# A change to a kernel

A Trainium2 kernel in Tile. Each change is traced through the code before it is run; then its result is given, and at the end why.

## The inputs

From the reference program:

~~~python
D_MODEL = 2048
BATCH = 1
SEQ = 256
DEPTH = 1
MIX_WIDTH = D_MODEL
ATTN_WIDTH = MIX_WIDTH // 2
CONV_WIDTH = MIX_WIDTH - ATTN_WIDTH
DIFF_HEAD_DIM = 64
DIFF_V_DIM = 2 * DIFF_HEAD_DIM
N_DIFF_HEADS = ATTN_WIDTH // DIFF_V_DIM
IN_COLS = 3 * ATTN_WIDTH + 2 * CONV_WIDTH
CONV_KERNEL = 31
D_FF = 5632
ROPE_THETA = 10000.0
Q_BLOCK = 128
RMS_EPS = 1e-6
LN_EPS = 1e-5
FFN_RESIDUAL_WEIGHT = 0.5
N_MOD = 9
POS_OFFSET_MAX = 1024
kernel_name = 'hybrid_diffattn_conformer_macaron_block'
_drawn_inputs = setup_inputs
def setup_inputs(seed: int = 0) -> dict:
    key = jax.random.key(seed)
    ks = jax.random.split(key, 32)
    f32 = jnp.float32
    D, F, L = D_MODEL, D_FF, DEPTH
    def nrm(k, shape, s):
        return jax.random.normal(k, shape, f32) * s
    gate_offset = jnp.repeat(jnp.tile(jnp.array([0.0, 0.0, 1.0], f32), 3), D)
    positions = (jnp.arange(SEQ, dtype=jnp.int32)[None, :]
                 + jax.random.randint(ks[2], (BATCH, 1), 0, POS_OFFSET_MAX, dtype=jnp.int32))
    return {
        'x': nrm(ks[0], (BATCH, SEQ, D), 1.0),
        'c': nrm(ks[1], (BATCH, D), 1.0),
        'positions': positions,
        'w_ada': nrm(ks[3], (L, D, N_MOD * D), 0.1 * D ** -0.5),
        'b_ada': nrm(ks[4], (L, N_MOD * D), 0.02) + gate_offset,
        'ffn1_norm': 1.0 + nrm(ks[5], (L, D), 0.02),
        'ffn1_w_gu': nrm(ks[6], (L, D, 2 * F), D ** -0.5),
        'ffn1_w_down': nrm(ks[7], (L, F, D), F ** -0.5),
        'mix_norm': 1.0 + nrm(ks[8], (L, D), 0.02),
        'w_in': nrm(ks[9], (L, D, IN_COLS), D ** -0.5),
        'q_norm': 1.0 + nrm(ks[10], (L, DIFF_HEAD_DIM), 0.02),
        'k_norm': 1.0 + nrm(ks[11], (L, DIFF_HEAD_DIM), 0.02),
        'lambda_q1': nrm(ks[12], (L, DIFF_HEAD_DIM), 0.1),
        'lambda_k1': nrm(ks[13], (L, DIFF_HEAD_DIM), 0.1),
        'lambda_q2': nrm(ks[14], (L, DIFF_HEAD_DIM), 0.1),
        'lambda_k2': nrm(ks[15], (L, DIFF_HEAD_DIM), 0.1),
        'subln': 1.0 + nrm(ks[16], (L, DIFF_V_DIM), 0.02),
        'conv_w': nrm(ks[17], (L, CONV_KERNEL, CONV_WIDTH), CONV_KERNEL ** -0.5),
        'conv_b': nrm(ks[18], (L, CONV_WIDTH), 0.02),
        'conv_ln_g': 1.0 + nrm(ks[19], (L, CONV_WIDTH), 0.02),
        'conv_ln_b': nrm(ks[20], (L, CONV_WIDTH), 0.02),
        'w_out': nrm(ks[21], (L, MIX_WIDTH, D), MIX_WIDTH ** -0.5),
        'ffn2_norm': 1.0 + nrm(ks[22], (L, D), 0.02),
        'ffn2_w_gu': nrm(ks[23], (L, D, 2 * F), D ** -0.5),
        'ffn2_w_down': nrm(ks[24], (L, F, D), F ** -0.5),
    }
def setup_inputs(seed=0):
    import zlib
    import numpy as np
    out = dict(_drawn_inputs(seed))
    spreads = {}
    factors = {'ffn1_norm': 5.569,
     'mix_norm': 3.45,
     'q_norm': 6.116,
     'k_norm': 6.576,
     'lambda_q2': 200.0,
     'subln': 155.055,
     'conv_b': 14.206,
     'conv_ln_g': 179.092,
     'conv_ln_b': 186.564,
     'ffn2_norm': 29.802,
     'lambda_q1': 3.284}
    for name, (base, spread) in spreads.items():
        noise = np.random.default_rng([zlib.crc32(name.encode()), seed]).standard_normal(out[name].shape)
        drawn = base * np.exp(spread * noise) if base else spread * noise
        out[name] = __import__('jax').numpy.asarray(drawn.astype(out[name].dtype))
    for name, factor in factors.items():
        out[name] = (out[name] * factor).astype(out[name].dtype)
    return out
~~~

## The kernel

This version passes the check below. Parts that the changes do not touch are left out, as marked.

~~~python
from collections import deque
from contextlib import ExitStack
import numpy as np
import concourse.bass as bass
import concourse.tile as tile
from concourse import mybir
from concourse._compat import with_exitstack
F32 = mybir.dt.float32
F32R = mybir.dt.float32r
BF16 = mybir.dt.bfloat16
I32 = mybir.dt.int32
AF = mybir.ActivationFunctionType
ALU = mybir.AluOpType
AX = mybir.AxisListType
P = 128
D = 2048
S = 256
NT = 2
KT = 16
F = 5632
NCH = 22
NFT = 44
# ... lines 23 to 28 stand in the diff
NEG = -1e30
_COLS = {}
def _cols():
    pos = 0
    for name, n in (("bada", 144), ("n1", 16), ("nm", 16), ("n2", 16), ("convw", 8 * CK), ("convb", 8),
                    ("lng", 8), ("lnb", 8), ("subln", 1), ("qn", DH), ("kn", DH), ("lam", 4 * DH),
                    ("inv", 32), ("ident", P), ("mask", P)):
        _COLS[name] = (pos, n)
        pos += n
    return pos
NCOLS = _cols()
@with_exitstack
def block_kernel(ctx: ExitStack, tc: tile.TileContext, x_in, c_in, pos_in, w_ada, small, w_gu1, w_dn1,
                 w_in, w_out, w_gu2, w_dn2, out):
    nc = tc.nc
    const = ctx.enter_context(tc.tile_pool(name="const", bufs=1))
    blkp = ctx.enter_context(tc.tile_pool(name="blkp", bufs=34))
    rawp = ctx.enter_context(tc.tile_pool(name="rawp", bufs=4))
    whp = ctx.enter_context(tc.tile_pool(name="whp", bufs=3))
    wlp = ctx.enter_context(tc.tile_pool(name="wlp", bufs=3))
    tmpp = ctx.enter_context(tc.tile_pool(name="tmpp", bufs=6))
    smp = ctx.enter_context(tc.tile_pool(name="smp", bufs=8))
    accp = ctx.enter_context(tc.tile_pool(name="accp", bufs=6, space=bass.MemoryType.PSUM))
    tpp = ctx.enter_context(tc.tile_pool(name="tpp", bufs=2, space=bass.MemoryType.PSUM))
    uid = [0]
    def nm(s):
        uid[0] += 1
        return f"{s}_{uid[0]}"
    def blk(shape, dtype=F32):
        return blkp.tile(shape, dtype, tag="blk", name=nm("blk"))
    def tmp(shape, dtype=F32):
        return tmpp.tile(shape, dtype, tag="tmp", name=nm("tmp"))
    def sm(shape, tag="sm"):
        return smp.tile(shape, F32, tag=tag, name=nm(tag))
    def acc_tile(shape=(P, 512)):
        return accp.tile(list(shape), F32, tag="acc", name=nm("acc"))
# ... lines 65 to 76 stand in the diff
    ident = col("ident")
    identb = const.tile([P, P], BF16, name="identb")
    nc.vector.tensor_copy(out=identb, in_=ident)
    maskb = const.tile([P, P], BF16, name="maskb")
    nc.vector.tensor_copy(out=maskb, in_=col("mask"))
    half = const.tile([P, 8], F32, name="half")
    nc.gpsimd.memset(half, -0.5)
    def rstd_of(ss, n, count, eps):
        nc.vector.tensor_scalar(out=ss, in0=ss, scalar1=1.0 / count, scalar2=eps, op0=ALU.mult, op1=ALU.add)
        nc.gpsimd.tensor_tensor(out=ss, in0=ss, in1=half[:, :n], op=ALU.pow)
    bg = deque()
    def fill(n):
        while n > 0 and bg:
            bg.popleft()()
            n -= 1
    def drain():
        while bg:
            bg.popleft()()
    ada_cols = {}
    def ada(j):
# ... lines 97 to 99 left out
        raw = rawp.tile([P, D], F32, tag="raw", name=nm("raw"))
        nc.sync.dma_start(out=raw, in_=w_ada[j])
        nc.vector.tensor_tensor_reduce(out=raw, in0=raw, in1=c_bc, scale=1.0, scalar=0.0, op0=ALU.mult,
                                       op1=ALU.add, accum_out=ada_cols[g][:, j % 8:j % 8 + 1])
        if j % 8 == 7:
            p0 = _COLS["bada"][0]
            nc.vector.tensor_add(out=ada_cols[g], in0=ada_cols[g], in1=cst[:, p0 + 8 * g:p0 + 8 * g + 8])
    ada_next = [0]
    credit = [0.0]
    def ada_until(j):
        while ada_next[0] < j:
            ada(ada_next[0])
            ada_next[0] += 1
    def ada_share(r, limit):
        credit[0] += r
        while credit[0] >= 1.0:
            credit[0] -= 1.0
            if ada_next[0] < limit:
                ada(ada_next[0])
                ada_next[0] += 1
    mods = {}
    def modulation(base, kb, norm):
        key = (base, kb)
        if key not in mods:
            a = ada_cols[(base + 8 * kb) // 8].rearrange("p (k two) -> p two k", two=2)
            G = const.tile([P, 4], F32, name=f"G{base}_{kb}")
            nc.vector.scalar_tensor_tensor(out=G, in0=a[:, 0, :], scalar=1.0, in1=col(norm)[:, 4 * kb:4 * kb + 4],
                                           op0=ALU.add, op1=ALU.mult)
            SH = const.tile([P, 4], F32, name=f"SH{base}_{kb}")
            nc.vector.tensor_copy(out=SH, in_=a[:, 1, :])
            mods[key] = (G, SH)
        return mods[key]
    def gate(base, scale):
        res = []
        for pr in range(2):
            b = blk([P, 2, 512])
            for i in range(2):
                n = 2 * pr + i
                tp = tp_tile((P, 4, P))
                for j in range(4):
                    g = base + 4 * n + j
                    nc.tensor.transpose(tp[:, j, :], ada_cols[g // 8][:, g % 8:g % 8 + 1].to_broadcast([P, P]), ident)
# ... lines 142 to 155 stand in the diff
    def mm3(acc, a, w, start, stop):
        ah, al = a
        wh, wl = w
# ... lines 159 to 226 stand in the diff
            tp = tp_tile((P, 2, S))
            for t in range(NT):
                nc.vector.tensor_add(out=p[:, t, :], in0=accs[t], in1=p[:, t, :])
                nc.scalar.activation(out=p[:, t, :256], in_=p[:, t, :256], func=AF.Silu)
                nc.vector.tensor_mul(out=p[:, t, 256:], in0=p[:, t, :256], in1=p[:, t, 256:])
                for i in range(2):
                    nc.tensor.transpose(tp[:, i, t * P:(t + 1) * P], p[:, t, 256 + i * P:256 + (i + 1) * P], ident)
            a = blk([P, 2, 2, S], F32R)
            split_from_psum(tp, a[:, 0], a[:, 1])
            aT[c] = a
        groups = [[0, 1, 2]] + [[c] for c in range(3, NCH)]
        pend = []
# ... lines 239 to 296 stand in the diff
    for t in range(NT):
        nc.vector.tensor_scalar(out=ang[:, t, :], in0=col("inv"), scalar1=pos_f[:, t:t + 1], scalar2=None,
                                op0=ALU.mult)
    trig = tmp([P, 2, NT, 32])
    two_pi = 2.0 * np.pi
    pieces, rest = [], two_pi
    for bits in (5, 13, 21):
        v = float(np.floor(rest * 2.0 ** bits) / 2.0 ** bits)
        pieces.append(v)
        rest -= v
    pieces.append(float(np.float32(rest)))
    magic = 1.5 * 2.0 ** 23
    for i, (quarter, shift) in enumerate(((0.25, np.pi / 2), (0.0, 0.0))):
        kq = tmp([P, NT, 32])
        nc.vector.tensor_scalar(out=kq, in0=ang, scalar1=1.0 / two_pi, scalar2=quarter, op0=ALU.mult, op1=ALU.add)
        nc.vector.tensor_scalar(out=kq, in0=kq, scalar1=magic, scalar2=None, op0=ALU.add)
        nc.vector.tensor_scalar(out=kq, in0=kq, scalar1=-magic, scalar2=None, op0=ALU.add)
        r = trig[:, i]
        src = ang
        for v in pieces:
            nc.vector.scalar_tensor_tensor(out=r, in0=kq, scalar=-v, in1=src, op0=ALU.mult, op1=ALU.add)
            src = r
        if shift:
            nc.vector.tensor_scalar(out=r, in0=r, scalar1=shift, scalar2=None, op0=ALU.add)
# ... lines 321 to 323 left out
    for name, sc in (("qn", 0.125), ("kn", 1.0)):
        g = col(name)
        gc = const.tile([P, NT, DH], F32, name=f"gc_{name}")
        gs = const.tile([P, NT, DH], F32, name=f"gs_{name}")
        for t in range(NT):
            for h2 in range(2):
                o = slice(32 * h2, 32 * h2 + 32)
                r = slice(32 - 32 * h2, 64 - 32 * h2)
                nc.vector.scalar_tensor_tensor(out=gc[:, t, o], in0=trig[:, 0, t, :], scalar=sc, in1=g[:, o],
                                               op0=ALU.mult, op1=ALU.mult)
                nc.vector.scalar_tensor_tensor(out=gs[:, t, o], in0=trig[:, 1, t, :], scalar=sc if h2 else -sc,
                                               in1=g[:, r], op0=ALU.mult, op1=ALU.mult)
        gcs[name] = (gc, gs)
    lam_p = col("lam")
    lsum = const.tile([P, 2], F32, name="lsum")
    for i in range(2):
        lt = tmp([P, DH])
        nc.vector.tensor_tensor_reduce(out=lt, in0=lam_p[:, 2 * i * DH:(2 * i + 1) * DH],
                                       in1=lam_p[:, (2 * i + 1) * DH:(2 * i + 2) * DH], scale=1.0, scalar=0.0,
                                       op0=ALU.mult, op1=ALU.add, accum_out=lsum[:, i:i + 1])
# ... lines 344 to 358 stand in the diff
        ct = 2 * cc + i
        y = ytile[ct // 4][:, ct % 4, :]
        p0 = _COLS["convw"][0] + ct * CK + j
        w = cst[:, p0:p0 + 1]
# ... lines 363 to 369 stand in the diff
        tp = tp_tile((P, 2, S))
        for t in range(NT):
            sg = tmp([P, 256])
            nc.scalar.activation(out=sg, in_=accs[t][:, 256:], func=AF.Sigmoid)
            u = tmp([P, 256])
            nc.vector.tensor_mul(out=u, in0=accs[t][:, :256], in1=sg)
            for i in range(2):
                nc.tensor.transpose(tp[:, i, t * P:(t + 1) * P], u[:, i * P:(i + 1) * P], ident)
        ub = blk([P, 2, S + CK - 1])
        nc.gpsimd.memset(ub[:, :, :CK - 1], 0.0)
        nc.scalar.copy(out=ub[:, :, CK - 1:], in_=tp)
        upad[cc] = ub
# ... lines 382 to 388 stand in the diff
            dst = blk([P, 4, S])
            qT[g] = dst
        else:
            dst = [blk([P, 4, S]) for _ in range(2)]
            nc.gpsimd.memset(dst[0][DH:, :, :], 0.0)
            nc.gpsimd.memset(dst[1][:DH, :, :], 0.0)
            kz[g] = dst
        for t in range(NT):
            a3 = accs[t].rearrange("p (h d) -> p h d", d=DH)
            sq = tmp([P, 8, DH])
            nc.scalar.activation(out=sq, in_=a3, func=AF.Square)
# ... lines 400 to 405 stand in the diff
            for h2 in range(2):
                o = slice(32 * h2, 32 * h2 + 32)
                r = slice(32 - 32 * h2, 64 - 32 * h2)
# ... lines 409 to 415 stand in the diff
                nc.tensor.transpose(tp[:, i, :], Af[:, i * P:(i + 1) * P], ident)
            ts = slice(t * P, (t + 1) * P)
            if name == "q":
                nc.scalar.copy(out=dst[:, :, ts], in_=tp)
            else:
                nc.scalar.copy(out=dst[0][:DH, :, ts], in_=tp[:DH])
                nc.scalar.copy(out=dst[1][DH:, :, ts], in_=tp[DH:])
    def v_chunk(g, accs):
        v = blk([P, NT, 512])
        for t in range(NT):
            nc.scalar.copy(out=v[:, t, :], in_=accs[t])
# ... lines 427 to 433 stand in the diff
            for kb in range(nk):
                o = sc[:, m, kb * P:(kb + 1) * P]
                nc.tensor.matmul(o, qT[g][:, hh_, qb * P:(qb + 1) * P], kz[g][m][:, hh_, kb * P:(kb + 1) * P],
                                 start=True, stop=kb != qb)
                if kb == qb:
# ... lines 439 to 460 stand in the diff
        for kb in range(nk):
            nc.tensor.matmul(av[:, hh_, :], aTs[:, kb, :], vv[g][:, kb, hh_ * P:(hh_ + 1) * P],
                             start=kb == 0, stop=kb == nk - 1)
        if hh_ == 3:
            sq = tmp([P, 4, P])
            nc.scalar.activation(out=sq, in_=av, func=AF.Square)
            rs = sm([P, 4], "rs4")
            nc.vector.tensor_reduce(out=rs, in_=sq, axis=AX.X, op=ALU.add)
            rstd_of(rs, 4, 2 * DH, RMS_EPS)
            on = tmp([P, 4, P])
            nc.vector.tensor_mul(out=on, in0=av, in1=rs.unsqueeze(2).to_broadcast([P, 4, P]))
            tp2 = tp_tile((P, 4, P))
            for i in range(4):
                nc.tensor.transpose(tp2[:, i, :], on[:, i, :], ident)
            if mh[g] is None:
                mh[g], ml[g] = blk([P, 4, S], F32R), blk([P, 4, S], F32R)
            ts = slice(qb * P, (qb + 1) * P)
            hi = mh[g][:, :, ts]
            nc.scalar.activation(out=hi, in_=tp2, func=AF.Identity, scale=sl)
# ... lines 480 to 490 stand in the diff
        for b in range(2):
            nc.vector.tensor_sub(out=ytile[b], in0=ytile[b], in1=mean.unsqueeze(1).to_broadcast([P, 4, S]))
# ... lines 493 to 504 stand in the diff
            for i in range(4):
                nc.scalar.activation(out=ytile[b][:, i, :], in_=ytile[b][:, i, :], func=AF.Silu,
                                     scale=cst[:, g0 + i:g0 + i + 1], bias=cst[:, b0 + i:b0 + i + 1])
# ... lines 508 to 586 stand in the diff
    g = {k: np.asarray(v) for k, v in inputs.items()}
    def cols(v, n):
        return v.reshape(n, P).T
    order = []
    for sh, sc, gt in ((0, 1, 2), (3, 4, 5), (6, 7, 8)):
        for k in range(KT):
            order += [(sc, k), (sh, k)]
        order += [(gt, k) for k in range(KT)]
    rows = [m * KT + k for m, k in order]
    w_ada = g["w_ada"][0].T.reshape(144, P, D)[rows]
    b_ada = g["b_ada"][0].reshape(144, P)[rows].T
    def rep(v):
        return np.broadcast_to(v.reshape(1, -1), (P, v.size))
    inv = (10000.0 ** (-np.arange(0, DH, 2, dtype=np.float64) / DH)).astype(np.float32)
    mask = np.where(np.arange(P)[None, :] <= np.arange(P)[:, None], 0.0, NEG).astype(np.float32)
    conv_w = g["conv_w"][0].T.reshape(8, P, CK).transpose(1, 0, 2).reshape(P, 8 * CK)
    parts = {
        "bada": b_ada, "n1": cols(g["ffn1_norm"][0], 16), "nm": cols(g["mix_norm"][0], 16),
        "n2": cols(g["ffn2_norm"][0], 16), "convw": conv_w, "convb": cols(g["conv_b"][0], 8),
        "lng": cols(g["conv_ln_g"][0], 8), "lnb": cols(g["conv_ln_b"][0], 8), "subln": cols(g["subln"][0], 1),
        "qn": rep(g["q_norm"][0]), "kn": rep(g["k_norm"][0]),
        "lam": rep(np.concatenate([g["lambda_q1"][0], g["lambda_k1"][0], g["lambda_q2"][0], g["lambda_k2"][0]])),
        "inv": rep(inv), "ident": np.eye(P, dtype=np.float32), "mask": mask,
    }
    small = np.concatenate([parts[n] for n in _COLS], axis=1)
    def tiles(w, cols_list):
        k = w.shape[0]
        w4 = w.reshape(k // 512, 4, P, -1)
        res = np.empty((len(cols_list), k // 512, P, 4, 512), w.dtype)
        for i, cl in enumerate(cols_list):
            o = 0
            for a, b in cl:
                res[i, :, :, :, o:o + b - a] = w4[..., a:b].transpose(0, 2, 1, 3)
                o += b - a
        return res.reshape(len(cols_list), k // 512, P, 2048)
    gu = [[(256 * c, 256 * c + 256), (F + 256 * c, F + 256 * c + 256)] for c in range(NCH)]
    dn = [[(512 * n, 512 * n + 512)] for n in range(4)]
    wi = [[(3072 + 256 * c, 3328 + 256 * c), (4096 + 256 * c, 4352 + 256 * c)] for c in range(4)]
# ... lines 625 to 631 stand in the diff
        "w_gu2": tiles(g["ffn2_w_gu"][0], gu), "w_dn2": tiles(g["ffn2_w_down"][0], dn),
    }
def kernel(**inputs):
    import concourse.bacc as bacc
    from concourse.bass_utils import run_bass_kernel_spmd
    nc = bacc.Bacc("TRN2", target_bir_lowering=False, num_devices=1, dynamic_dma_scratch_size=1024)
    arrays, args = {}, []
    for name, a in _layout(inputs).items():
        arrays[f"in_{name}_dram"] = a
        args.append(nc.dram_tensor(f"in_{name}_dram", a.shape, mybir.dt.from_np(a.dtype), kind="ExternalInput").ap())
    o = nc.dram_tensor("out_0_dram", (S, D), F32, kind="ExternalOutput").ap()
    with tile.TileContext(nc) as tc:
        block_kernel(tc, *args, o)
    r = run_bass_kernel_spmd(nc, [arrays], core_ids=[0])
    return r.results[0]["out_0_dram"].reshape(1, S, D)
~~~

## The check

Each version is built for the chip and then run in the instruction-level simulator with its race detector on. The run must end, and the outputs must be finite and agree with the reference within bounds. A version can fail by a data race, a semaphore race, a deadlock, NaN or inf, wrong values, a read of memory that it has not written, or a refusal by the build. The simulator fills memory that was never written with NaN and refuses most reads of bytes that still belong to an earlier tile. Tile gives a tile its slot at its first write; tiles of one tag take their slots in the order in which the code first writes them, while other ready work may be reordered; a deadlock over slots is found when the kernel is built. The race detector takes semaphore waits and drains, with what follows from them, as order. Queue order serves between TensorE's matmuls and transposes, except in the row-tile case below; on another engine it does not order a compute instruction's write after an earlier compute instruction's read, whatever the distance. It also counts as data races, when nothing orders them, two engines on one PSUM bank and 32-partition quadrant, reads included; two matmuls from different row tiles of one tiling mode into one bank and quadrant; and two Pool instructions in which different Q7 cores both read or both write the same 16 partitions, the cores being counted from each operand's start partition. A wait on an engine's compute instruction covers its earlier compute instructions. Most reads of SBUF or PSUM bytes last written under another tensor's name are refused, padding included.

## Change 1, to the kernel above

~~~diff
--- before.py
+++ after.py
@@ -23,6 +23,7 @@
 H = 8
 DH = 64
 CK = 31
+TAPS = 7
 RMS_EPS = 1e-6
 LN_EPS = 1e-5
 LAM_INIT = 0.8 - 0.6 * float(np.exp(-0.3 * 0))
@@ -65,12 +66,20 @@
     def tp_tile(shape=(P, 512)):
         return tpp.tile(list(shape), F32, tag="tp", name=nm("tp"))
     c_bc = const.tile([P, D], F32, name="c_bc")
-    nc.sync.dma_start(out=c_bc, in_=c_in.partition_broadcast(P))
+    c_row = [blk([1, 1024]) for _ in range(2)]
+    ones_r = tmp([1, P])
+    nc.gpsimd.memset(ones_r, 1.0)
+    for i in range(2):
+        nc.sync.dma_start(out=c_row[i], in_=c_in[:, i * 1024:(i + 1) * 1024])
+        for j in range(2):
+            pc = acc_tile()
+            nc.tensor.matmul(pc, ones_r, c_row[i][:, j * 512:(j + 1) * 512], start=True, stop=True)
+            o = (2 * i + j) * 512
+            nc.scalar.activation(out=c_bc[:, o:o + 512], in_=pc, func=AF.Silu)
     cst = const.tile([P, NCOLS], F32, name="cst")
     nc.scalar.dma_start(out=cst, in_=small)
     pos_i = const.tile([P, NT], I32, name="pos_i")
     nc.scalar.dma_start(out=pos_i, in_=pos_in)
-    nc.scalar.activation(out=c_bc, in_=c_bc, func=AF.Silu)
     def col(name):
         p0, n = _COLS[name]
         return cst[:, p0:p0 + n]
@@ -142,14 +151,14 @@
                 nc.scalar.mul(out=b[:, i, :], in_=tp.rearrange("p a b -> p (a b)"), mul=scale)
                 res.append(b[:, i, :])
         return res
-    def w_tile(src):
+    def w_tile(src, held=False):
         raw = rawp.tile([P, 4, 512], F32, tag="raw", name=nm("raw"))
         nc.sync.dma_start(out=raw, in_=src.rearrange("p (k n) -> p k n", k=4))
         parts = []
         for h in range(2):
-            hi = whp.tile([P, 2, 512], F32R, tag="whi", name=nm("whi"))
+            hi = blk([P, 2, 512], F32R) if held else whp.tile([P, 2, 512], F32R, tag="whi", name=nm("whi"))
             nc.scalar.copy(out=hi, in_=raw[:, 2 * h:2 * h + 2, :])
-            lo = wlp.tile([P, 2, 512], F32R, tag="wlo", name=nm("wlo"))
+            lo = blk([P, 2, 512], F32R) if held else wlp.tile([P, 2, 512], F32R, tag="wlo", name=nm("wlo"))
             nc.vector.tensor_sub(out=lo, in0=raw[:, 2 * h:2 * h + 2, :], in1=hi.bitcast(F32))
             parts.append((hi, lo))
         return lambda j: (parts[j // 2][0][:, j % 2, :], parts[j // 2][1][:, j % 2, :])
@@ -159,68 +168,90 @@
         nc.tensor.matmul(acc, ah, wh, start=start, stop=False)
         nc.tensor.matmul(acc, ah, wl, start=False, stop=False)
         nc.tensor.matmul(acc, al, wh, start=False, stop=stop)
-    def mm_tile(accs, w, act, k0, start, stop, tmajor=False):
-        order = [(t, j) for t in range(NT) for j in range(4)] if tmajor else \
-                [(t, j) for j in range(4) for t in range(NT)]
-        for t, j in order:
-            mm3(accs[t], act(k0 + j, t), w(j), start and j == 0, stop and j == 3)
+    def mm_tile(accs, w, act, k0, start, stop, ts=(0, 1)):
+        for j in range(4):
+            for t in ts:
+                mm3(accs[t], act(k0 + j, t), w(j), start and j == 0, stop and j == 3)
     def split_from_psum(tp, hi, lo):
         nc.scalar.copy(out=hi, in_=tp)
         nc.vector.tensor_sub(out=lo, in0=tp, in1=hi.bitcast(F32))
     x = []
-    ss = sm([P, NT, 4], "ss")
     def square_sum(n, t, dst):
         q = tmp([P, 512])
         nc.scalar.activation(out=q, in_=x[n][:, t, :], func=AF.Square, accum_out=dst[:, t, n:n + 1])
-    def norm_begin(ss_):
-        rs = []
-        for t in range(NT):
+    class Norm:
+        def __init__(self, base, norm, ss_):
+            self.base, self.norm, self.ss = base, norm, ss_
+            self.r = [None] * NT
+            self.hh, self.hl = [None] * 4, [None] * 4
+            self.done = set()
+        def rstd(self, t):
             r = sm([P, 1], "rstd")
-            nc.vector.tensor_reduce(out=r, in_=ss_[:, t, :], axis=AX.X, op=ALU.add)
+            nc.vector.tensor_reduce(out=r, in_=self.ss[:, t, :], axis=AX.X, op=ALU.add)
             rstd_of(r, 1, D, RMS_EPS)
-            rs.append(r)
-        hh = [blk([P, 4, S], F32R) for _ in range(4)]
-        hl = [blk([P, 4, S], F32R) for _ in range(4)]
-        return rs, hh, hl
-    def norm_piece(st, kb, base, norm, ts=(0, 1)):
-        rs, hh, hl = st
-        G, SH = modulation(base, kb, norm)
-        for t in ts:
+            self.r[t] = r
+        def piece(self, kb, t, fine=False):
+            if (kb, t) in self.done:
+                return
+            self.done.add((kb, t))
+            if self.r[t] is None:
+                self.rstd(t)
+            if self.hh[kb] is None:
+                self.hh[kb], self.hl[kb] = blk([P, 4, S], F32R), blk([P, 4, S], F32R)
+            G, SH = modulation(self.base, kb, self.norm)
             xn = tmp([P, 512])
-            nc.vector.tensor_scalar(out=xn, in0=x[kb][:, t, :], scalar1=rs[t], scalar2=None, op0=ALU.mult)
+            if fine:
+                nc.vector.tensor_scalar(out=xn, in0=x[kb][:, t, :], scalar1=self.r[t], scalar2=None, op0=ALU.mult)
+            else:
+                nc.scalar.activation(out=xn, in_=x[kb][:, t, :], func=AF.Copy, scale=self.r[t])
             tp = tp_tile((P, 4, P))
             for j in range(4):
                 nc.tensor.transpose(tp[:, j, :], xn[:, j * P:(j + 1) * P], ident)
             hf = tmp([P, 4, P])
+            hi = self.hh[kb][:, :, t * P:(t + 1) * P]
+            lo = self.hl[kb][:, :, t * P:(t + 1) * P]
             for j in range(4):
-                nc.vector.tensor_scalar(out=hf[:, j, :], in0=tp[:, j, :], scalar1=G[:, j:j + 1],
-                                        scalar2=SH[:, j:j + 1], op0=ALU.mult, op1=ALU.add)
-            hi = hh[kb][:, :, t * P:(t + 1) * P]
-            nc.scalar.copy(out=hi, in_=hf)
-            nc.vector.tensor_sub(out=hl[kb][:, :, t * P:(t + 1) * P], in0=hf, in1=hi.bitcast(F32))
-    def h_act(st):
-        _, hh, hl = st
-        return lambda k, t: (hh[k // 4][:, k % 4, t * P:(t + 1) * P], hl[k // 4][:, k % 4, t * P:(t + 1) * P])
-    def ffn(st, base, norm, w_gu, w_dn, gate_base, ada_a, ada_b, last):
-        nonlocal ss
-        act = h_act(st)
-        parts = []
-        for c in range(NCH):
+                if fine or j < 2:
+                    nc.vector.tensor_scalar(out=hf[:, j, :], in0=tp[:, j, :], scalar1=G[:, j:j + 1],
+                                            scalar2=SH[:, j:j + 1], op0=ALU.mult, op1=ALU.add)
+                else:
+                    nc.scalar.activation(out=hf[:, j, :], in_=tp[:, j, :], func=AF.Identity, scale=G[:, j:j + 1],
+                                         bias=SH[:, j:j + 1])
+                if fine:
+                    nc.scalar.copy(out=hi[:, j, :], in_=hf[:, j, :])
+                    nc.vector.tensor_sub(out=lo[:, j, :], in0=hf[:, j, :], in1=hi[:, j, :].bitcast(F32))
+            if not fine:
+                nc.scalar.copy(out=hi, in_=hf)
+                nc.vector.tensor_sub(out=lo, in0=hf, in1=hi.bitcast(F32))
+        def act(self, k, t):
+            sl_ = (slice(None), k % 4, slice(t * P, (t + 1) * P))
+            return self.hh[k // 4][sl_], self.hl[k // 4][sl_]
+    HOLD = 3
+    def ffn(st, w_gu, w_dn, gate_base, ada_a, ada_b, nxt):
+        base = st.base
+        act = st.act
+        parts = [None] * NCH
+        def stage_a(c, w, accs, ts):
+            mm_tile(accs, w, act, 0, True, True, ts)
+            if parts[c] is None:
+                parts[c] = blk([P, NT, 512])
+            for t in ts:
+                nc.scalar.copy(out=parts[c][:, t, :], in_=accs[t])
+        def pieces():
+            for kb in range(1, 4):
+                if ada_next[0] >= base + 8 * kb + 8:
+                    for t in range(NT):
+                        st.piece(kb, t)
+        first = [(c, w_tile(w_gu[c, 0], True), [acc_tile() for _ in range(NT)]) for c in range(HOLD)]
+        for t in range(NT):
+            for c, w, accs in first:
+                stage_a(c, w, accs, (t,))
+        ada_share(ada_a[0] * HOLD, ada_a[1])
+        for c in range(HOLD, NCH):
             w = w_tile(w_gu[c, 0])
-            accs = [acc_tile() for _ in range(NT)]
-            mm_tile(accs, w, act, 0, True, True)
-            p = blk([P, NT, 512])
-            nc.scalar.copy(out=p[:, 0, :], in_=accs[0])
-            nc.scalar.copy(out=p[:, 1, :], in_=accs[1])
-            parts.append(p)
+            stage_a(c, w, [acc_tile() for _ in range(NT)], (0, 1))
             ada_share(ada_a[0], ada_a[1])
-            for kb in range(1, 4):
-                if (base, kb) not in mods and ada_next[0] >= base + 8 * kb + 8:
-                    norm_piece(st, kb, base, norm)
-        ada_until(base + 32)
-        for kb in range(1, 4):
-            if (base, kb) not in mods:
-                norm_piece(st, kb, base, norm)
+            pieces()
         aT = [None] * NCH
         def finish(c, accs):
             p = parts[c]
@@ -239,58 +270,75 @@
         for g in groups:
             accs = {c: [acc_tile() for _ in range(NT)] for c in g}
             for pc in range(1, 4):
+                ada_until(base + 8 * pc + 8)
+                pieces()
                 for c in g:
                     w = w_tile(w_gu[c, pc])
                     mm_tile(accs[c], w, act, 4 * pc, pc == 1, pc == 3)
-                    ada_share(ada_b[0], ada_b[1])
+                    if len(g) > 1:
+                        ada_share(ada_a[0], ada_a[1])
+                        pieces()
+                    else:
+                        ada_share(ada_b[0], ada_b[1])
                     if pc == 1:
                         while pend:
                             finish(*pend.pop(0))
             for c in g:
                 pend.append((c, accs[c]))
-        last_pend = pend
         def a_act(k, t):
             a = aT[k // 2]
             return a[:, 0, k % 2, t * P:(t + 1) * P], a[:, 1, k % 2, t * P:(t + 1) * P]
-        nss = sm([P, NT, 4], "ss")
         gbc = None
-        def evac(n, accs):
-            for t in range(NT):
+        def evac(n, accs, ts=(0, 1)):
+            for t in ts:
                 m = tmp([P, 512])
                 nc.vector.tensor_mul(out=m, in0=accs[t], in1=gbc[n])
                 nc.vector.tensor_add(out=x[n][:, t, :], in0=x[n][:, t, :], in1=m)
-                if last:
+                if nxt is None:
                     nc.sync.dma_start(out=out[t * P:(t + 1) * P, n * 512:(n + 1) * 512], in_=x[n][:, t, :])
                 else:
-                    square_sum(n, t, nss)
+                    square_sum(n, t, nxt.ss)
         prev = None
         for n in range(4):
             accs = [acc_tile() for _ in range(NT)]
+            held = []
             for pc in range(11):
-                w = w_tile(w_dn[n, pc])
-                mm_tile(accs, w, a_act, 4 * pc, pc == 0, pc == 10, tmajor=(n == 3 and pc == 10))
+                hold = n == 3 and pc >= 11 - HOLD
+                w = w_tile(w_dn[n, pc], hold)
                 ada_share(ada_b[0], ada_b[1])
+                if hold:
+                    held.append((pc, w))
+                    continue
+                mm_tile(accs, w, a_act, 4 * pc, pc == 0, pc == 10)
                 if pc == 0:
-                    while last_pend:
-                        finish(*last_pend.pop(0))
+                    while pend:
+                        finish(*pend.pop(0))
                     if prev is not None:
                         evac(*prev)
                         prev = None
                 if n == 0 and pc == 2:
                     ada_until(gate_base + 16)
                     gbc = gate(gate_base, 0.5)
+            if held:
+                if nxt is not None:
+                    ada_until(nxt.base + 8)
+                for t in range(NT):
+                    for pc, w in held:
+                        mm_tile(accs, w, a_act, 4 * pc, pc == 0, pc == 10, (t,))
+                    evac(n, accs, (t,))
+                    if nxt is not None:
+                        nxt.piece(0, t, True)
             prev = (n, accs)
-        evac(*prev)
-        ss = nss
-    ada_until(2)
+    norm1 = Norm(0, "n1", sm([P, NT, 4], "ss"))
+    norm_m = Norm(48, "nm", sm([P, NT, 4], "ss"))
+    norm2 = Norm(96, "n2", sm([P, NT, 4], "ss"))
     for n in range(4):
         b = blk([P, NT, 512])
         nc.sync.dma_start(out=b, in_=x_in[:, n * 512:(n + 1) * 512].rearrange("(t p) n -> p t n", p=P))
         x.append(b)
+        for t in range(NT):
+            square_sum(n, t, norm1.ss)
     ada_until(8)
-    for n in range(4):
-        for t in range(NT):
-            square_sum(n, t, ss)
     pos_f = const.tile([P, NT], F32, name="pos_f")
     nc.vector.tensor_copy(out=pos_f, in_=pos_i)
     ang = const.tile([P, NT, 32], F32, name="ang")
@@ -344,15 +392,11 @@
     nlam = const.tile([P, 1], F32, name="nlam")
     sl = const.tile([P, 1], F32, name="sl")
     nc.vector.tensor_scalar(out=sl, in0=col("subln"), scalar1=1.0 - LAM_INIT, scalar2=None, op0=ALU.mult)
-    st = norm_begin(ss)
-    norm_piece(st, 0, 0, "n1")
-    ffn(st, 0, "n1", w_gu1, w_dn1, 32, (0.78, 32), (0.5, 96), False)
-    ada_until(96)
-    st = norm_begin(ss)
-    for kb in range(4):
-        norm_piece(st, kb, 48, "nm", (0,))
-        norm_piece(st, kb, 48, "nm", (1,))
-    act = h_act(st)
+    for t in range(NT):
+        norm1.piece(0, t, True)
+    ffn(norm1, w_gu1, w_dn1, 32, (0.78, 32), (0.72, 104), norm_m)
+    st = norm_m
+    act = st.act
     upad = [None] * 4
     ytile = [blk([P, 4, S]) for _ in range(2)]
     def conv_tap(cc, i, j):
@@ -363,7 +407,7 @@
         u = upad[cc][:, i, j:j + S]
         if j == 0:
             b0 = _COLS["convb"][0] + ct
-            nc.vector.tensor_scalar(out=y, in0=u, scalar1=w, scalar2=cst[:, b0:b0 + 1], op0=ALU.mult, op1=ALU.add)
+            nc.scalar.activation(out=y, in_=u, func=AF.Identity, scale=w, bias=cst[:, b0:b0 + 1])
         else:
             nc.vector.scalar_tensor_tensor(out=y, in0=u, scalar=w, in1=y, op0=ALU.mult, op1=ALU.add)
     def conv_chunk(cc, accs):
@@ -382,7 +426,7 @@
         for j in range(CK):
             for i in range(2):
                 bg.append(lambda i=i, j=j: conv_tap(cc, i, j))
-    qT, kz, vv = {}, {}, {}
+    qT, kz, vv, rq_of = {}, {}, {}, {}
     def qk_chunk(name, g, accs):
         gc, gs = gcs["qn" if name == "q" else "kn"]
         if name == "q":
@@ -400,6 +444,8 @@
             rs = sm([P, 8], "rs8")
             nc.vector.tensor_reduce(out=rs, in_=sq, axis=AX.X, op=ALU.add)
             rstd_of(rs, 8, DH, RMS_EPS)
+            if name == "q":
+                rq_of[g, t] = rs
             A = tmp([P, 8, DH])
             nc.vector.tensor_mul(out=A, in0=a3, in1=gc[:, t, :].unsqueeze(1).to_broadcast([P, 8, DH]))
             B = tmp([P, 8, DH])
@@ -409,7 +455,8 @@
                 nc.vector.tensor_mul(out=B[:, :, o], in0=a3[:, :, r],
                                      in1=gs[:, t, o].unsqueeze(1).to_broadcast([P, 8, 32]))
             nc.vector.tensor_add(out=A, in0=A, in1=B)
-            nc.vector.tensor_mul(out=A, in0=A, in1=rs.unsqueeze(2).to_broadcast([P, 8, DH]))
+            if name == "k":
+                nc.vector.tensor_mul(out=A, in0=A, in1=rs.unsqueeze(2).to_broadcast([P, 8, DH]))
             tp = tp_tile((P, 4, P))
             Af = A.rearrange("p h d -> p (h d)")
             for i in range(4):
@@ -427,7 +474,8 @@
         vv[g] = v
     mh, ml = [None] * 4, [None] * 4
     avs = {}
-    def attn_unit(g, qb, hh_):
+    aTs_of = {}
+    def attn_probs(g, qb, hh_):
         nk = qb + 1
         sc = acc_tile((P, 2, S))
         for m in range(2):
@@ -439,22 +487,27 @@
                     nc.tensor.matmul(o, identb, maskb, start=False, stop=True)
         nmax = sm([P, 2], "nmax")
         nc.vector.tensor_reduce(out=nmax, in_=sc[:, :, :nk * P], axis=AX.X, op=ALU.max, negate=True)
+        rq = rq_of[g, qb][:, 2 * hh_:2 * hh_ + 2]
+        nc.vector.tensor_mul(out=nmax, in0=nmax, in1=rq)
         pr = tmp([P, 2, S])
         sums = sm([P, 2], "sums")
         for m in range(2):
             nc.scalar.activation(out=pr[:, m, :nk * P], in_=sc[:, m, :nk * P], func=AF.Exp, bias=nmax[:, m:m + 1],
-                                 scale=1.0, accum_out=sums[:, m:m + 1])
+                                 scale=rq[:, m:m + 1], accum_out=sums[:, m:m + 1])
         nc.vector.reciprocal(out=sums, in_=sums)
         nc.vector.tensor_mul(out=sums[:, 1:2], in0=sums[:, 1:2], in1=nlam)
-        nc.vector.tensor_scalar(out=pr[:, 1, :nk * P], in0=pr[:, 1, :nk * P], scalar1=sums[:, 1:2], scalar2=None,
-                                op0=ALU.mult)
+        nc.scalar.activation(out=pr[:, 1, :nk * P], in_=pr[:, 1, :nk * P], func=AF.Copy, scale=sums[:, 1:2])
         nc.vector.scalar_tensor_tensor(out=pr[:, 0, :nk * P], in0=pr[:, 0, :nk * P], scalar=sums[:, 0:1],
                                        in1=pr[:, 1, :nk * P], op0=ALU.mult, op1=ALU.add)
         tp = tp_tile((P, 2, P))
         for kb in range(nk):
             nc.tensor.transpose(tp[:, kb, :], pr[:, 0, kb * P:(kb + 1) * P], ident)
-        aTs = tmp([P, 2, P])
-        nc.scalar.copy(out=aTs[:, :nk, :], in_=tp[:, :nk, :])
+        if hh_ == 0:
+            aTs_of[g, qb] = blk([P, 4, 2, P])
+        nc.scalar.copy(out=aTs_of[g, qb][:, hh_, :nk, :], in_=tp[:, :nk, :])
+    def attn_av(g, qb, hh_):
+        nk = qb + 1
+        aTs = aTs_of[g, qb][:, hh_]
         if hh_ == 0:
             avs[(g, qb)] = acc_tile((P, 4, P))
         av = avs[(g, qb)]
@@ -480,11 +533,9 @@
             nc.vector.scalar_tensor_tensor(out=ml[g][:, :, ts], in0=tp2, scalar=sl, in1=hi.bitcast(F32),
                                            op0=ALU.mult, op1=ALU.subtract)
     def conv_ln():
-        mean = acc_tile((P, S))
+        mean = tp_tile((P, S))
         ones = tmp([P, P])
         nc.gpsimd.memset(ones, 1.0 / 1024.0)
-        hs = tmp([P, S])
-        nc.gpsimd.memset(hs, -0.5)
         for ct in range(8):
             nc.tensor.matmul(mean, ones, ytile[ct // 4][:, ct % 4, :], start=ct == 0, stop=ct == 7)
         sqs = []
@@ -493,12 +544,17 @@
             q = blk([P, 4, S])
             nc.scalar.activation(out=q, in_=ytile[b], func=AF.Square)
             sqs.append(q)
-        var = acc_tile((P, S))
-        for ct in range(8):
-            nc.tensor.matmul(var, ones, sqs[ct // 4][:, ct % 4, :], start=ct == 0, stop=ct == 7)
-        rs = tmp([P, S])
-        nc.vector.tensor_scalar(out=rs, in0=var, scalar1=LN_EPS, scalar2=None, op0=ALU.add)
-        nc.gpsimd.tensor_tensor(out=rs, in0=rs, in1=hs, op=ALU.pow)
+        var = tp_tile((P, NT))
+        for t in range(NT):
+            for ct in range(8):
+                nc.tensor.matmul(var[:, t:t + 1], sqs[ct // 4][:, ct % 4, t * P:(t + 1) * P], ones[:, :1],
+                                 start=ct == 0, stop=ct == 7)
+        rv = sm([P, NT], "rv")
+        nc.vector.tensor_scalar(out=rv, in0=var, scalar1=LN_EPS, scalar2=None, op0=ALU.add)
+        nc.gpsimd.tensor_tensor(out=rv, in0=rv, in1=half[:, :NT], op=ALU.pow)
+        rs = tp_tile((P, S))
+        for t in range(NT):
+            nc.tensor.transpose(rs[:, t * P:(t + 1) * P], rv[:, t:t + 1].to_broadcast([P, P]), ident)
         for b in range(2):
             nc.vector.tensor_mul(out=ytile[b], in0=ytile[b], in1=rs.unsqueeze(1).to_broadcast([P, 4, S]))
             g0, b0 = _COLS["lng"][0] + 4 * b, _COLS["lnb"][0] + 4 * b
@@ -508,79 +564,95 @@
             mh[2 + b], ml[2 + b] = blk([P, 4, S], F32R), blk([P, 4, S], F32R)
             nc.scalar.copy(out=mh[2 + b], in_=ytile[b])
             nc.vector.tensor_sub(out=ml[2 + b], in0=ytile[b], in1=mh[2 + b].bitcast(F32))
-    pend = []
+    kinds = [("q", 0), ("k", 0), ("q", 1), ("k", 1), ("v", 0), ("v", 1)]
+    probs, avq = deque(), deque()
     def finish_mix(ci, accs):
         if ci < 4:
             conv_chunk(ci, accs)
+            return
+        kind, g = kinds[ci - 4]
+        if kind == "v":
+            v_chunk(g, accs)
+            avq.extend((g, qb, h_) for qb in range(2) for h_ in range(4))
         else:
-            kind, g = "qkv"[(ci - 4) % 3], (ci - 4) // 3
-            if kind == "v":
-                v_chunk(g, accs)
+            qk_chunk(kind, g, accs)
+            if kind == "k":
+                probs.extend((g, qb, h_) for qb in range(2) for h_ in range(4))
+    pend = []
+    for ci in range(10):
+        accs = [acc_tile() for _ in range(NT)]
+        held = []
+        for pc in range(4):
+            hold = ci == 0 and pc < HOLD
+            for t in range(NT):
+                st.piece(pc, t) if not hold else None
+            w = w_tile(w_in[ci, pc], hold)
+            if hold:
+                held.append((pc, w))
+                if pc < HOLD - 1:
+                    continue
+                for t in range(NT):
+                    for p_, w_ in held:
+                        st.piece(p_, t)
+                        mm_tile(accs, w_, act, 4 * p_, p_ == 0, p_ == 3, (t,))
             else:
-                qk_chunk(kind, g, accs)
-    units = deque()
-    def lam_now():
-        nc.scalar.activation(out=lsum, in_=lsum, func=AF.Exp)
-        nc.vector.tensor_sub(out=nlam, in0=lsum[:, 1:2], in1=lsum[:, 0:1])
-        nc.vector.tensor_scalar(out=nlam, in0=nlam, scalar1=-LAM_INIT, scalar2=None, op0=ALU.add)
-    for g in [[0, 1], [2], [3]] + [[c] for c in range(4, 10)]:
-        accs = {c: [acc_tile() for _ in range(NT)] for c in g}
-        for pc in range(4):
-            for c in g:
-                w = w_tile(w_in[c, pc])
-                mm_tile(accs[c], w, act, 4 * pc, pc == 0, pc == 3)
-                if pc == 0:
-                    while pend:
-                        finish_mix(*pend.pop(0))
-                    if c == 7:
-                        lam_now()
-                        for qb in range(2):
-                            for hh_ in range(4):
-                                units.append((0, qb, hh_))
-                fill(6)
-                if units:
-                    attn_unit(*units.popleft())
-        for c in g:
-            pend.append((c, accs[c]))
-    while units:
-        attn_unit(*units.popleft())
+                mm_tile(accs, w, act, 4 * pc, pc == 0, pc == 3)
+            if pc == 0:
+                while pend:
+                    finish_mix(*pend.pop(0))
+            fill(TAPS)
+            if probs:
+                attn_probs(*probs.popleft())
+            if avq:
+                attn_av(*avq.popleft())
+        if ci == 7:
+            nc.scalar.activation(out=lsum, in_=lsum, func=AF.Exp)
+            nc.vector.tensor_sub(out=nlam, in0=lsum[:, 1:2], in1=lsum[:, 0:1])
+            nc.vector.tensor_scalar(out=nlam, in0=nlam, scalar1=-LAM_INIT, scalar2=None, op0=ALU.add)
+        pend.append((ci, accs))
+    gbc = gate(80, 1.0)
     while pend:
         finish_mix(*pend.pop(0))
-    drain()
-    conv_ln()
-    for qb in range(2):
-        for hh_ in range(4):
-            attn_unit(1, qb, hh_)
-    gbc = gate(80, 1.0)
+    while probs:
+        attn_probs(*probs.popleft())
+    while avq:
+        attn_av(*avq.popleft())
     def m_act(k, t):
         return mh[k // 4][:, k % 4, t * P:(t + 1) * P], ml[k // 4][:, k % 4, t * P:(t + 1) * P]
-    nss = sm([P, NT, 4], "ss")
-    def evac_out(n, accs):
-        for t in range(NT):
+    def evac_out(n, accs, ts=(0, 1)):
+        for t in ts:
             m = tmp([P, 512])
             nc.vector.tensor_mul(out=m, in0=accs[t], in1=gbc[n])
             nc.vector.tensor_add(out=x[n][:, t, :], in0=x[n][:, t, :], in1=m)
-            square_sum(n, t, nss)
-    prev = []
-    for g in ([0, 1], [2], [3]):
-        accs = {n: [acc_tile() for _ in range(NT)] for n in g}
-        order = (0, 2, 3, 1)
-        for i, pc in enumerate(order):
-            for n in g:
-                w = w_tile(w_out[n, pc])
-                mm_tile(accs[n], w, m_act, 4 * pc, i == 0, i == 3, tmajor=(n == 3 and i == 3))
-                if i == 0:
-                    while prev:
-                        evac_out(*prev.pop(0))
-        for n in g:
-            prev.append((n, accs[n]))
-    while prev:
-        evac_out(*prev.pop(0))
-    ss = nss
+            square_sum(n, t, norm2.ss)
     ada_until(104)
-    st = norm_begin(ss)
-    norm_piece(st, 0, 96, "n2")
-    ffn(st, 96, "n2", w_gu2, w_dn2, 128, (0.78, 128), (0.5, 144), True)
+    accs = {}
+    for pc in range(4):
+        if pc == 2:
+            drain()
+            conv_ln()
+        for n in range(3):
+            if pc == 0:
+                accs[n] = [acc_tile() for _ in range(NT)]
+            w = w_tile(w_out[n, pc])
+            mm_tile(accs[n], w, m_act, 4 * pc, pc == 0, pc == 3)
+            fill(TAPS)
+    last = [acc_tile() for _ in range(NT)]
+    held = []
+    for pc in range(4):
+        w = w_tile(w_out[3, pc], pc > 0)
+        if pc == 0:
+            mm_tile(last, w, m_act, 0, True, False)
+            for n in range(3):
+                evac_out(n, accs[n])
+        else:
+            held.append((pc, w))
+    for t in range(NT):
+        for pc, w in held:
+            mm_tile(last, w, m_act, 4 * pc, False, pc == 3, (t,))
+        evac_out(3, last, (t,))
+        norm2.piece(0, t, True)
+    ffn(norm2, w_gu2, w_dn2, 128, (0.78, 128), (0.5, 144), None)
 def _f(a):
     return np.ascontiguousarray(a)
 def _layout(inputs):
@@ -625,7 +697,7 @@
     for hg in range(2):
         wi += [[(1024 * m + 512 * hg, 1024 * m + 512 * hg + 512)] for m in range(3)]
     return {
-        "x": _f(g["x"][0]), "c": _f(g["c"][0]), "positions": _f(g["positions"][0].reshape(NT, P).T),
+        "x": _f(g["x"][0]), "c": _f(g["c"]), "positions": _f(g["positions"][0].reshape(NT, P).T),
         "w_ada": _f(w_ada), "small": _f(small),
         "w_gu1": tiles(g["ffn1_w_gu"][0], gu), "w_dn1": tiles(g["ffn1_w_down"][0], dn),
         "w_in": tiles(g["w_in"][0], wi), "w_out": tiles(g["w_out"][0], dn),
~~~

### Trace

1. Hunks in order.
 - `TAPS = 7` is new.
 - `c_bc` now comes from `c_row` (tag blk, `[1,1024]`), `ones_r` (tag tmp), four `pc` accumulators and a Silu per 512 columns.
 - `w_tile` gains `held`, which draws hi/lo from blk instead of whi/wlo.
 - `mm_tile` takes `ts`. The `Norm` class replaces `norm_begin`/`norm_piece`/`h_act`, with some work moved to the scalar engine.
 - `ffn` holds three weight tiles at its start and for the last three `pc` of `n == 3`.
 - Three `ss` tiles are made up front, and the norm1 square sums move into the x loop.
 - The first conv tap becomes an activation.
 - `rq_of` keeps q's rstd, and q is no longer scaled in `A`.
 - Attention splits into `attn_probs` and `attn_av`, with `aTs_of` in blk.
 - `conv_ln` moves its PSUM to tag tp, with a transposed variance.
 - The mix loop is reordered with `kinds`, `probs` and `avq`. `lam_now` is inlined under `if ci == 7`.
 - w_out accumulates three column groups together, then the fourth. `_layout` gives `c` as `[1,2048]`.

2. `c_bc`. Each matmul has K=1, M=128, N=512: one PSUM bank, start and stop both true. `c_in[:, i*1024:(i+1)*1024]` matches the new `[1,2048]`. For i=0,1 and j=0,1, o = 0, 512, 1024, 1536, so all 2048 columns are written. `ones_r` is set on its single partition. Sound.

3. blk count in `ffn` (34 slots). Start: x 4, first h pair 2, held 3×4 = 12, parts 3: 21. The held tiles then go; parts reach 22, h 8, x 4: exactly 34. Does `a` in `finish` need a 35th slot? Its first write follows the transposes that are the last reads of `parts[c]`, so one slot frees first. At the end of n=3, pc 0..7 have consumed aT[0..15]; x 4 + gate 2 + aT 6 + held 12 + next h pair 2 = 26. It fits.

4. acc slots (6). The three held chunks take exactly six. In w_out, `accs` for n=0..2 holds six, and `last` is first written before `evac_out` stands in the code. Can evac run first? It reads finished `accs` and uses vector and scalar only, depending on nothing from `last`; ready work may be reordered ahead of the slot wait. The cycle does not form.

5. `conv_ln`. mean, var and rs share two tp slots; mean's last read is the `tensor_sub` before the squares that feed var, so rs can take mean's slot. The var group for t=0 is stopped before t=1's start. The Trainium skill's PSUM page says `first_mm` clears bits in the bank, not data, so column 0 survives. `rv` is `[P,2]` in SBUF for the Pool pow, which is legal. Each broadcast transpose turns a token column into a row on every partition, as `rs` needs.

6. q scaling. Head 2·hh+m of `rq_of[g, qb]` matches `qT[g][:, hh_]` with `kz[g][m]`, and rstd is positive, so max·rq is the max of the scaled scores. rs8 tiles: q0 2, k0 2, q1 2, k1 2, making 8 in 8 slots. Consistent.

7. Mix loop order. `kinds` gives ci=4 q0, 5 k0, 6 q1, 7 k1, 8 v0, 9 v1. `pend.append((ci, accs))` is at the end of each ci; `finish_mix` runs in the next ci at `pc == 0`.
 - ci=5, pc=0: finishes ci=4 (q0); probs is empty.
 - ci=6, pc=0: finishes ci=5 (k0). `if kind == "k": probs.extend(...)` queues eight units for g=0. Right after, in the same trip, `if probs: attn_probs(*probs.popleft())` runs (0,0,0).
 - ci=6, pc=1..3: (0,0,1) to (0,0,3). ci=7, pc=0..3: (0,1,0) to (0,1,3).
 - ci=8 and 9: the g=1 units. ci=9: av units of g=0, whose `aTs_of` exist by then.

8. What does `attn_probs` read that is made elsewhere? `qT`, `kz` and `rq_of` for g=0 are written in the finishes of ci=4 and 5. It also has `nc.vector.tensor_mul(out=sums[:, 1:2], in0=sums[:, 1:2], in1=nlam)`. Who writes `nlam`?
 - `nlam = const.tile([P, 1], F32, name="nlam")` only declares it; the lines after it write `sl`.
 - The writers are `nc.vector.tensor_sub(out=nlam, ...)` and the `tensor_scalar` after it, under `if ci == 7:`, indented outside the `pc` loop. They are traced after all four trips of ci=7.

9. So all eight g=0 units, from ci=6 pc=0 through ci=7 pc=3, read `nlam` before any write. Could scheduling move the write ahead? Dependencies come from access history in code order: a read traced before the write makes the later write wait for the read, not the reverse. The old code called `lam_now()` before appending units, and that order is gone. `nlam` has its own name in const with bufs=1, so no earlier write under that name can supply the bytes.

10. Consequence if the read is let through: unwritten bytes are NaN, `sums[:,1]` becomes NaN, it scales `pr[:, 1]`, is added into `pr[:, 0]`, and reaches `aTs_of` and the mix output. The root is a read of unwritten memory, which the check counts as such.

11. Remaining blk in the mix: x 4, h 8, ytile 2, upad up to 4, qT up to 2, kz up to 4, vv 1, aTs 4, mh/ml 2, at most 31 in ci=9; h frees before the gate. w_out later: x 4, gate 2, mh/ml 8, held 12, h pair 2 = 28. No slot deadlock shows.

12. Forecast: the slot counts close, so the build should get through its slots. The certain fault on every schedule is the read of `nlam` in the first `attn_probs` at ci=6, two chunks before its write. It should be met as a read of never-written memory; a NaN report, or a builder refusal of a tile read before its first write, is the less likely form.

Verdict before the run: it reads memory that it has not written, or goes out of bounds (chance of passing: 3 in 100).

### Result

The version read memory that it had not written, or went out of bounds.

~~~text
RuntimeError: Attempt to read data for sbuf tensor nlam_215 (id: 51) accessed memory that's uninitialized
~~~

## Trying a fix

Steps 8 and 9 of the trace already found this fault. The message's sbuf tensor `nlam_215` (id: 51) is their `nlam`, reported as uninitialized because `attn_probs` runs from ci=6 while its writers stand under `if ci == 7:`. A repair has to trace both writers before the first `attn_probs` at ci=6; the guard alone sets that.

~~~diff
--- before.py
+++ after.py
@@ -606,5 +606,5 @@
             if avq:
                 attn_av(*avq.popleft())
-        if ci == 7:
+        if ci == 5:
             nc.scalar.activation(out=lsum, in_=lsum, func=AF.Exp)
             nc.vector.tensor_sub(out=nlam, in0=lsum[:, 1:2], in1=lsum[:, 0:1])
~~~

After ci=5 `lsum` already holds both sums and no unit has been popped, so both `nlam` writes are traced before the first read, and Tile makes that read wait. The move adds no tile, so the totals stay at 8 rs8 tiles, at most 6 acc banks and at most 34 blk slots. The remaining risk is a fault in code after this read, such as the tp-tagged variance in `conv_ln` or the held tiles of w_out; their counts and groups close on recounting. Chance of passing: 88 in 100.

The patched version gave wrong values.

~~~text
output 0 (1, 256, 2048): relative error 1.141e+00 (under 2e-2 is asked for); farthest at (0, 116, 1754): -453.4530029296875 for 1365.11376953125
~~~

### A second try, on top of the first

The first cause held: the `nlam_215` read is gone, and a fault it hid now shows as wrong values, relative error 1.141e+00 where under 2e-2 is asked for. Change 1 set `kinds` to q0, k0, q1, k1, v0, v1 for ci=4 to 9, while the loop still loads `w_in[ci, pc]`. `_layout` still appends, for each `hg`, m=0, 1, 2: q0, k0, v0, q1, k1, v1. So ci=6 treats the v0 product as q1, ci=7 treats q1 as k1, and ci=8 treats k1 as v0; only ci=4, 5 and 9 agree. Each pair is a finite product of the right shape, so nothing earlier stopped it. The columns must be packed in the order of `kinds`. Mending `_layout` keeps the change's new chunk order, which attention's two queues need.

~~~diff
--- before.py
+++ after.py
@@ -695,6 +695,6 @@
     dn = [[(512 * n, 512 * n + 512)] for n in range(4)]
     wi = [[(3072 + 256 * c, 3328 + 256 * c), (4096 + 256 * c, 4352 + 256 * c)] for c in range(4)]
-    for hg in range(2):
-        wi += [[(1024 * m + 512 * hg, 1024 * m + 512 * hg + 512)] for m in range(3)]
+    for m, hg in ((0, 0), (1, 0), (0, 1), (1, 1), (2, 0), (2, 1)):
+        wi += [[(1024 * m + 512 * hg, 1024 * m + 512 * hg + 512)]]
     return {
         "x": _f(g["x"][0]), "c": _f(g["c"]), "positions": _f(g["positions"][0].reshape(NT, P).T),
~~~

With m as q, k, v and hg as the group, the six tuples match `kinds` entry by entry, so each finish gets its own columns. The patch alters only host packing: shapes, slots and instruction order stay as in the run that completed. The residual risk is a second numerical slip behind this one; the q scaling, the transposed variance, the held accumulation flags and the modulation counts all come out right on recounting. Chance of passing: 94 in 100.

The patched version passed the check.

The run confirms both repairs: the code order of `nlam` and the match of `_layout` with `kinds` (the patched version was not run on a chip). The patch cures both faults and gives up nothing that the change set out to do. One claim is too strong: "which attention's two queues need". By the code (that order was not run), the queues would also work in the old chunk order, since `probs` fills after each k and `avq` after each v.

## Why change 1 failed

Two rules decide the first fault. A VectorE instruction, such as the `tensor_mul` with `nlam`, may not read unwritten SBUF, which comes from the check. Tile tracks dependencies in code order, so a write traced after a read waits for it and cannot move ahead. Before the change, `lam_now()` ran before `units.append`, which protected the same read. A chip would be harmed (not run): the g=0 units would scale by whatever bytes lay there.

The second fault, wrong values, breaks a different rule: a list naming what each chunk holds must match the packing that feeds it. Before the change, `"qkv"[(ci - 4) % 3]` with `(ci - 4) // 3` gave the order that `_layout` packs.

The trace in hindsight. The forecast was right about the failing version. Steps 8 and 9 decided it, on the trip order worked out in step 7, and both hold.

A deadlock over slots is found when the kernel is built, and the error is a read of data in the run, so the build got through its slots, as steps 3, 4 and 11 held. Step 12's preference for a read error over a NaN report was a guess, and the message settles it.

One fault was missed: step 7 lists `kinds` but never compares it with `for hg in range(2): wi += ...`. The first try missed it too. Its run gave wrong values once the read was mended, and the patched version, with the packing mended as well, passed.

To carry over. When a change makes a consumer run earlier, as by splitting a unit or reordering a loop, find every value it reads, small constants included, and check that its writer is traced before the first consumer; check too that a reordered list still matches the layout that feeds it.
